# A change to a kernel

A Trainium2 kernel in Tile. Each change is traced through the code before it is run; then its result is given, and at the end why.

## The reference

~~~python
import jax, jax.numpy as jnp
from jax import lax
import numpy as np
D_MODEL = 1024
BATCH = 1
SEQ = 512
DEPTH = 2
CHUNK = 64
N_MIXERS = 2
N_CONV_LAYERS = (DEPTH + 1) // 2
N_SSD_LAYERS = DEPTH // 2
N_MOD = 6
EPS = 1e-6
SC_WIDTH = 3
M_EXPAND = 2
M_D_INNER = M_EXPAND * D_MODEL
M_HEAD_DIM = 64
M_N_HEADS = M_D_INNER // M_HEAD_DIM
M_N_GROUPS = 8
M_HEADS_PER_GROUP = M_N_HEADS // M_N_GROUPS
M_D_STATE = 128
M_CONV_WIDTH = 4
M_CONV_DIM = M_D_INNER + 2 * M_N_GROUPS * M_D_STATE
M_IN_DIM = M_D_INNER + M_CONV_DIM + M_N_HEADS
SSD_CHUNK = CHUNK
D_FF = -(-8 * D_MODEL // (3 * 256)) * 256
kernel_name = "hybrid_shortconv_ssd_streaming_trunk"
def rms_normalize(x):
    xf = x.astype(jnp.float32)
    xf = xf * lax.rsqrt(jnp.mean(xf * xf, axis=-1, keepdims=True) + EPS)
    return xf.astype(x.dtype)
def rmsnorm(x, g):
    return rms_normalize(x) * g
def causal_depthwise_conv(x, w):
    k_width = w.shape[0]
    s = x.shape[1]
    xp = jnp.pad(x, ((0, 0), (k_width - 1, 0), (0, 0)))
    y = w[0] * xp[:, 0:s]
    for k in range(1, k_width):
        y = y + w[k] * xp[:, k:k + s]
    return y
def short_conv_mixer(h, w_in, conv_w, w_out):
    b_gate, c_gate, v = jnp.split(h @ w_in, 3, axis=-1)
    u = causal_depthwise_conv(c_gate * v, conv_w)
    return (b_gate * u) @ w_out
def ssd_chunked(xh, dt, a, bm, cm):
    bsz, s, g, r, p = xh.shape
    n = bm.shape[-1]
    nc, l = s // SSD_CHUNK, SSD_CHUNK
    dtype = xh.dtype
    xdt = (xh * dt[..., None].astype(dtype)).reshape(bsz, nc, l, g, r, p)
    bm = bm.reshape(bsz, nc, l, g, n)
    cm = cm.reshape(bsz, nc, l, g, n)
    cs = jnp.cumsum((dt * a).reshape(bsz, nc, l, g, r), axis=2)
    causal = jnp.tril(jnp.ones((l, l), dtype=bool))[None, None, :, :, None, None]
    seg = cs[:, :, :, None] - cs[:, :, None]
    decay = jnp.exp(jnp.where(causal, seg, -jnp.inf)).astype(dtype)
    cb = jnp.einsum('bclgn,bcsgn->bclsg', cm, bm)
    y_diag = jnp.einsum('bclsgr,bcsgrp->bclgrp', cb[..., None] * decay, xdt)
    decay_to_end = jnp.exp(cs[:, :, -1:] - cs).astype(dtype)
    states = jnp.einsum('bclgn,bclgr,bclgrp->bcgrpn', bm, decay_to_end, xdt)
    chunk_decay = jnp.exp(cs[:, :, -1]).astype(dtype)
    def step(state, inp):
        st, dec = inp
        return state * dec[..., None, None] + st, state
    h0 = jnp.zeros((bsz, g, r, p, n), dtype)
    _, prev = lax.scan(step, h0, (jnp.moveaxis(states, 1, 0), jnp.moveaxis(chunk_decay, 1, 0)))
    prev = jnp.moveaxis(prev, 0, 1)
    y_off = jnp.einsum('bclgn,bcgrpn,bclgr->bclgrp', cm, prev, jnp.exp(cs).astype(dtype))
    return (y_diag + y_off).reshape(bsz, s, g, r, p)
def ssd_mixer(h, w_in, conv_w, conv_b, dt_bias, a_log, d_skip, norm_g, w_out):
    bsz, s, _ = h.shape
    g, r, p, n = M_N_GROUPS, M_HEADS_PER_GROUP, M_HEAD_DIM, M_D_STATE
    z, xbc, dt_raw = jnp.split(h @ w_in, [M_D_INNER, M_D_INNER + M_CONV_DIM], axis=-1)
    xbc = jax.nn.silu(causal_depthwise_conv(xbc, conv_w) + conv_b)
    xs, bm, cm = jnp.split(xbc, [M_D_INNER, M_D_INNER + g * n], axis=-1)
    xs = xs.reshape(bsz, s, g, r, p)
    bm = bm.reshape(bsz, s, g, n)
    cm = cm.reshape(bsz, s, g, n)
    dt = jax.nn.softplus(dt_raw.astype(jnp.float32) + dt_bias.astype(jnp.float32)).reshape(bsz, s, g, r)
    a = -jnp.exp(a_log.astype(jnp.float32)).reshape(g, r)
    y = ssd_chunked(xs, dt, a, bm, cm) + d_skip.reshape(g, r)[:, :, None] * xs
    y = y.reshape(bsz, s, M_D_INNER) * jax.nn.silu(z)
    y = rms_normalize(y.reshape(bsz, s, g, M_D_INNER // g)).reshape(bsz, s, M_D_INNER) * norm_g
    return y @ w_out
def swiglu_ffn(h, w_in, w_out):
    gate, up = jnp.split(h @ w_in, 2, axis=-1)
    return (jax.nn.silu(gate) * up) @ w_out
def setup_inputs(seed: int = 0) -> dict:
    key = jax.random.key(seed)
    ks = jax.random.split(key, 20)
    f32 = jnp.float32
    nrm = lambda k, shape, scale: jax.random.normal(k, shape, f32) * scale
    dt_init = jnp.exp(jax.random.uniform(ks[11], (N_SSD_LAYERS, M_N_HEADS), f32,
                                         np.log(1e-3), np.log(1e-1)))
    return {
        "x": nrm(ks[0], (BATCH, SEQ, D_MODEL), 1.0),
        "c": nrm(ks[1], (BATCH, D_MODEL), 1.0),
        "ada_w": nrm(ks[2], (D_MODEL, DEPTH * N_MOD * D_MODEL), 0.5 * D_MODEL ** -0.5),
        "ada_b": nrm(ks[3], (DEPTH * N_MOD * D_MODEL,), 0.02),
        "norm_g": 1.0 + nrm(ks[4], (DEPTH, 4, D_MODEL), 0.02),
        "a_w_in": nrm(ks[5], (N_CONV_LAYERS, D_MODEL, 3 * D_MODEL), D_MODEL ** -0.5),
        "a_conv_w": nrm(ks[6], (N_CONV_LAYERS, SC_WIDTH, D_MODEL), SC_WIDTH ** -0.5),
        "a_w_out": nrm(ks[7], (N_CONV_LAYERS, D_MODEL, D_MODEL), D_MODEL ** -0.5),
        "m_w_in": nrm(ks[8], (N_SSD_LAYERS, D_MODEL, M_IN_DIM), D_MODEL ** -0.5),
        "m_conv_w": nrm(ks[9], (N_SSD_LAYERS, M_CONV_WIDTH, M_CONV_DIM), M_CONV_WIDTH ** -0.5),
        "m_conv_b": nrm(ks[10], (N_SSD_LAYERS, M_CONV_DIM), 0.02),
        "m_dt_bias": dt_init + jnp.log(-jnp.expm1(-dt_init)),
        "m_a_log": jnp.log(jax.random.uniform(ks[12], (N_SSD_LAYERS, M_N_HEADS), f32, 1.0, 16.0)),
        "m_d": 1.0 + nrm(ks[13], (N_SSD_LAYERS, M_N_HEADS), 0.1),
        "m_norm_g": 1.0 + nrm(ks[14], (N_SSD_LAYERS, M_D_INNER), 0.02),
        "m_w_out": nrm(ks[15], (N_SSD_LAYERS, M_D_INNER, D_MODEL), M_D_INNER ** -0.5),
        "f_w_in": nrm(ks[16], (DEPTH, D_MODEL, 2 * D_FF), D_MODEL ** -0.5),
        "f_w_out": nrm(ks[17], (DEPTH, D_FF, D_MODEL), D_FF ** -0.5),
    }
def reference(x, c, ada_w, ada_b, norm_g, a_w_in, a_conv_w, a_w_out, m_w_in, m_conv_w,
              m_conv_b, m_dt_bias, m_a_log, m_d, m_norm_g, m_w_out, f_w_in, f_w_out):
    bsz = x.shape[0]
    mod = (jax.nn.silu(c) @ ada_w + ada_b).reshape(bsz, DEPTH, 2, 3, D_MODEL)
    for i in range(DEPTH):
        j = i // N_MIXERS
        shift, scale, gate = (mod[:, i, 0, k][:, None, :] for k in range(3))
        h = rmsnorm(x, norm_g[i, 0]) * (1.0 + scale) + shift
        if i % N_MIXERS == 0:
            y = short_conv_mixer(h, a_w_in[j], a_conv_w[j], a_w_out[j])
        else:
            y = ssd_mixer(h, m_w_in[j], m_conv_w[j], m_conv_b[j], m_dt_bias[j], m_a_log[j],
                          m_d[j], m_norm_g[j], m_w_out[j])
        x = x + gate * rmsnorm(y, norm_g[i, 1])
        shift, scale, gate = (mod[:, i, 1, k][:, None, :] for k in range(3))
        h = rmsnorm(x, norm_g[i, 2]) * (1.0 + scale) + shift
        y = swiglu_ffn(h, f_w_in[i], f_w_out[i])
        x = x + gate * rmsnorm(y, norm_g[i, 3])
    return x
_drawn_inputs = setup_inputs
def setup_inputs(seed=0):
    import zlib
    import numpy as np
    out = dict(_drawn_inputs(seed))
    spreads = {}
    factors = {'norm_g': 2.715, 'm_conv_b': 8.0, 'm_d': 28.264, 'm_norm_g': 42.831}
    for name, (base, spread) in spreads.items():
        noise = np.random.default_rng([zlib.crc32(name.encode()), seed]).standard_normal(out[name].shape)
        drawn = base * np.exp(spread * noise) if base else spread * noise
        out[name] = __import__('jax').numpy.asarray(drawn.astype(out[name].dtype))
    for name, factor in factors.items():
        out[name] = (out[name] * factor).astype(out[name].dtype)
    return out
~~~

## The kernel

This version passes the check below. Parts that the changes do not touch are left out, as marked.

~~~python
from contextlib import ExitStack
import concourse.bass as bass
import concourse.tile as tile
from concourse import mybir
from concourse.masks import make_identity, make_upper_triangular
from concourse._compat import with_exitstack
F32 = mybir.dt.float32
F32R = mybir.dt.float32r
AF = mybir.ActivationFunctionType
ALU = mybir.AluOpType
AX = mybir.AxisListType
PSUM = bass.MemoryType.PSUM
DRAM = bass.MemoryType.DRAM
P = 128
T = 512
D = 1024
KD = D // P
DFF = 2816
NF = DFF // P
# ... lines 20 to 39 left out
):
    nc = tc.nc
    dma = nc.sync.dma_start
# ... lines 43 to 50 left out
    hp = ctx.enter_context(tc.tile_pool(name="hp", bufs=1))
# ... lines 52 to 54 left out
        return ps.tile(list(shape), F32, tag="aux", name=name, bufs=4)
# ... lines 56 to 136 left out
    def ada_stage(j0, n, stage):
        res = []
        for b in range(2):
            c0 = b * D + j0 * P
            parts = []
            for q in range(n):
                st = stage()
                rows = slice(q * D // n, (q + 1) * D // n)
                dma(st, ada_w[rows, c0:c0 + n * P].rearrange("(k p) f -> p k f", p=P))
# ... lines 146 to 148 left out
    def ada_first(j, i, staged, cpad):
# ... lines 150 to 169 left out
        dve.tensor_reduce(sums, pa[:, 256:512].rearrange("p (b g r) -> p b g r", b=2, r=32)[:, :, :, 0],
                          axis=AX.X, op=ADD)
# ... lines 172 to 177 left out
    def load_w(srcs, nk=KD, k0=0, later=None):
        st = wst_p.tile([P, 8, 256], F32, tag="wst", name="wst")
        o = 0
        for m, c0, n in srcs:
            dma(st[:, :nk, o:o + n], m[k0 * P:(k0 + nk) * P, c0:c0 + n].rearrange("(k p) f -> p k f", p=P))
            o += n
        res = []
        for b in range(o // P):
            w = whl_p.tile([P, 2, 8, P], F32R, tag="whl", name="whl")
            sw = st[:, :nk, b * P:(b + 1) * P]
            if later is None:
                split_w(sw, w, nk)
            else:
                later.append((lambda sw=sw, w=w: act.copy(w[:, 0, :nk, :], sw),
                              lambda sw=sw, w=w: dve.tensor_tensor(w[:, 1, :nk, :], sw,
                                                                   w[:, 0, :nk, :].bitcast(F32), SUB)))
            res.append(w)
        return res
    def load_wo(m, hf, k0, nk, later=None, stage=None):
        src = m[k0 * P:(k0 + nk) * P, hf * T:(hf + 1) * T].rearrange("(k p) f -> p k f", p=P)
        if stage is None:
            st = wst_p.tile([P, 4, T], F32, tag="wst", name="wsto")
            dma(st[:, :nk, :], src)
        res = []
        for k in range(0, nk, 2):
# ... lines 203 to 205 left out
            else:
                sk = stage()
                dma(sk, src[:, k:k + 2, :])
            if later is None:
                split_w(sk, w, 2)
            else:
                later.append(lambda sk=sk, w=w: split_w(sk, w, 2))
            res += [(k0 + k, w, 0), (k0 + k + 1, w, 1)]
        return res
    def load_rows(m, hf, k0, nk, stage=None):
        src = m[k0 * P:(k0 + nk) * P, hf * T:(hf + 1) * T].rearrange("(k p) f -> p k f", p=P)
        if stage is None:
            st = wst_p.tile([P, 4, T], F32, tag="wst", name="wsto")
            dma(st[:, :nk, :], src)
            raws = [st[:, k:k + 2, :] for k in range(0, nk, 2)]
        else:
            raws = [stage() for _ in range(0, nk, 2)]
            for k, raw in enumerate(raws):
                dma(raw, src[:, 2 * k:2 * k + 2, :])
# ... lines 225 to 228 left out
        return [lambda k=k, raw=raw: split(2 * k, raw) for k, raw in enumerate(raws)]
    def load_lead(srcs, tile4, later=None):
        st = wst_p.tile([P, 8, 256], F32, tag="wst", name="wst")
        o = 0
        for m, c0, n in srcs:
            dma(st[:, :, o:o + n], m[:, c0:c0 + n].rearrange("(k p) f -> p k f", p=P))
# ... lines 235 to 239 left out
        for b in range(o // P):
            parts = [tile4([P, 2, 4, P], F32R, "whl4") for _ in range(2)]
            for i, w in enumerate(parts):
                def op(w=w, src=st[:, 4 * i:4 * i + 4, b * P:(b + 1) * P]):
                    split_w(src, w, 4)
                if later is None:
                    op()
                else:
                    later.append(op)
            res.append(parts)
        return res
    def w_at(w, hl, kk):
        return w[kk // 4][:, hl, kk % 4, :] if isinstance(w, list) else w[:, hl, kk, :]
# ... lines 253 to 263 left out
    def in_chunk(w, h):
        pst = mm_ps("ip")
        mm_chunk(pst, w, h)
        return pst
    def h_tiles():
        return [hp.tile([P, 2, T], F32R, tag=f"h{j}", name=f"h{j}") for j in range(KD)]
# ... lines 270 to 275 left out
    def put_gates(s, bank=aux_ps):
# ... lines 277 to 281 left out
        dma(gate_d[s], gr)
        yield
    def make_gg(s, gg):
        gg = gg()
        dma(gg, gate_d[s].rearrange("j p -> (j p)").partition_broadcast(P))
# ... lines 287 to 315 left out
""".split()
    LATE = 3
    def out_begin(s, w, get_act, K, gg, xn_tile, first, lead, after, stage=None, ys=None, held=None, values=(),
                  begin=0, fed=None, opens=None):
# ... lines 320 to 322 left out
        def mm_tiles(hf, ks, tiles, get=get_act):
            for k, wt, kk in ks:
                a = get(k)
                for t in tiles:
                    tk = slice(t * P, (t + 1) * P)
                    pst = ys[hf][t]
                    for i, (al, wl) in enumerate(((0, 0), (0, 1), (1, 0))):
                        pe.matmul(pst, a[:, al, tk], wt[:, wl, kk, :], start=i == 0 and k == (opens[hf][t] if opens else 0),
                                  stop=k == K - 1 and i == 2, skip_group_check=bool(held or opens))
        def pieces(hf):
            kl = K - (2, 4)[hf]
            k = begin
# ... lines 335 to 350 left out
        class Boundary:
            def __init__(self, tail):
                self.tail = tail
# ... lines 354 to 359 left out
            def cols(self, hf):
                return slice(hf * T, (hf + 1) * T)
            def m0(self, _, t):
                mm_tiles(0, self.tail[0], [t])
            def m1a(self, _, t):
                mm_tiles(1, self.tail[1][:2], [t])
            def m1b(self, _, t):
                mm_tiles(1, self.tail[1][2:], [t])
# ... lines 368 to 376 left out
            def yg_(self, hf, t):
# ... lines 378 to 380 left out
                dve.tensor_mul(self.yg[hf, t], src, gg[0][:, self.cols(hf)])
# ... lines 382 to 391 left out
            def x(self, hf, t):
                c = self.cols(hf)
                dve.scalar_tensor_tensor(xt[t][:, c], self.yg[hf, t], self.st[t]["s1"], xt[t][:, c], MUL, ADD)
                if s == 3:
                    dma(out[0, t * P:(t + 1) * P, c], xt[t][:, c])
            def x_end(self):
                for q, put in zip(HALVES, (dma_s, dma)):
# ... lines 399 to 401 left out
            def xs(self, hf, t):
# ... lines 403 to 405 left out
                src, ss = xt[t][:, self.cols(hf)], st["s4"][:, hf:hf + 1]
# ... lines 407 to 420 left out
            def xn_(self, hf, t):
                dst, src, r = self.xn[t][hf], xt[t][:, self.cols(hf)], self.st[t]["s3"]
# ... lines 423 to 462 left out
            def run(self, step):
# ... lines 464 to 468 left out
        def finish(tail=None, ws=None, hooks=()):
            if tail == ():
                return mm_tiles
            bd = Boundary(tail or [load_wo(w, 0, K - 2, 2), load_wo(w, 1, K - 4, 4)])
            if s < 3:
                bd.ws = ws or lead()
            with tc.manual_schedule(engines={PE_ENGINE, mybir.EngineType.Activation, mybir.EngineType.DVE}):
                if s == 3:
                    for t in range(4):
                        for step in "m0 sq0 b1 yg0 m1a m1b sq1 yg1 rt1 rc1 x0 x1".split()[:11 if t == 3 else None]:
                            bd.run(f"{step}_{t}")
                    bd.x_end()
                    return None
                for step in BOUNDARY:
                    bd.run(step)
# ... lines 484 to 497 left out
    class Units:
        FACTORS = {"P1": ("X", 0, "A"), "P2": ("X", 4, "B"), "P3": ("S", 0, "C"), "P4": ("Z", 4, "A"),
                   "P5": ("Y", 0, "C"), "P6": ("Y", 4, "A"), "P7": ("Z", 0, "A")}
        FIRST = ("P1", "P5", "P2")
        def __init__(self, w1, h, tq, sums_w, s_tile, raw_at, gates, raw_done, count):
            self.w1, self.h, self.tq, self.sums_w = w1, h, tq, sums_w
            self.s_tile, self.raw_at, self.gates, self.raw_done, self.count = s_tile, raw_at, gates, raw_done, count
            self.staged, self.wts, self.banks, self.outs = {}, {}, {}, {}
        def cols(self, u, f, kh=None):
            c0 = u % 2 * DFF + (4 + u // 2 * 2 + f) * P
            rows = slice(0, D) if kh is None else slice(kh * T, (kh + 1) * T)
            return self.w1[rows, c0:c0 + P].rearrange("(k p) f -> p k f", p=P)
        def fetch(self, u):
            st, sg = wst_p.tile([P, 16, P], F32, tag="wst", name="wsu"), self.sums_w[:, u % 2]
            self.staged[u] = st, sg
            if u < self.count:
                dma(sg[:, 0], self.cols(u, 1, 0))
# ... lines 515 to 521 stand in the diff
                add_(flat2(sg[:, 0]), flat2(sg[:, 1]))
            if u:
                add_(flat2(st[:, 8:12, :]), flat2(self.staged[u - 1][0][:, 0:4, :]))
        def split(self, kind, u, dst, src):
            self.wts[kind, u] = dst
            act.copy(dst[:, 0], src)
            dve.tensor_tensor(dst[:, 1], src, dst[:, 0].bitcast(F32), SUB)
        def split_x(self, u):
            self.high_x(u)
            self.low_x(u)
        def high_x(self, u):
            dst = self.wts["X", u] = whole()
            act.copy(dst[:, 0], self.staged[u][0][:, 0:8, :])
        def low_x(self, u):
            dst = self.wts["X", u]
            dve.tensor_tensor(dst[:, 1], self.staged[u][0][:, 0:8, :], dst[:, 0].bitcast(F32), SUB)
# ... lines 538 to 556 left out
        def product(self, u, q):
# ... lines 558 to 560 left out
            dst, w = self.banks[r, u][:, HALVES[0]], self.wts[kind, u]
            for k in range(4):
                for i, (wl, al) in enumerate(((0, 0), (0, 1), (1, 0))):
# ... lines 564 to 582 left out
        def c22(self, u):
            o, (lo, hi) = self.out_of(u, 1), HALVES
            dve.scalar_tensor_tensor(o[:, hi], self.banks["A", u][:, lo], -1.0, o[:, hi], MUL, SUB)
            if u % 2 == 0:
                act.activation(o[:, hi], o[:, hi], AF.Silu)
# ... lines 588 to 638 left out
    with ExitStack() as ph:
        sums_p, first_p = ExitStack(), ExitStack()
        gx = ph.enter_context(tc.tile_pool(name="gx", bufs=1, side="right", reuse_waits="tile"))
        ada_p.append(sums_p.enter_context(tc.tile_pool(name="adap", bufs=3, side="right", reuse_waits="tile")))
        actp = first_p.enter_context(tc.tile_pool(name="actp", bufs=22, reuse_waits="tile"))
# ... lines 644 to 655 left out
        h = [hp.tile([P, 2, T], F32R, tag=f"h{j}", name=f"h{j}") for j in range(4)]
# ... lines 657 to 660 left out
        xn = [hp.tile([P, D], F32, tag=f"h{4 + t}", name=f"xn{t}") for t in range(4)]
# ... lines 662 to 664 left out
        def lead_load(kp, step=2):
            st = lead_src[kp] = wst_p.tile([P, 2, 768], F32, tag="wst", name="wst_l")
            for k in range(0, 2, step):
                yield
                for i, c0 in enumerate((D, 2 * D, 0)):
                    dma(st[:, k:k + step, i * 256:(i + 1) * 256],
# ... lines 671 to 683 left out
        def rows_stat(t, cols, eng, acc):
            if eng is act:
                act.activation(xn[t][:, cols], xt[t][:, cols], AF.Square, accum_out=acc)
            else:
                dve.scalar_tensor_tensor(xn[t][:, cols], xt[t][:, cols], 1.0, xt[t][:, cols], MUL, MUL,
                                         accum_out=acc)
        def rows_scale(t, cols, eng):
            r = ss[:, t:t + 1]
            if eng is act:
                act.activation(xn[t][:, cols], xt[t][:, cols], AF.Copy, scale=r)
            else:
                dve.tensor_scalar(xn[t][:, cols], xt[t][:, cols], r, None, MUL)
# ... lines 696 to 700 left out
        def stage_cols(j0, n):
            cols = ada_stage(j0, n, lambda: actp.tile([P, 8 // n, n * P], F32, tag="a", name="ada_st0"))
            staged.extend([(q, cols) for q in range(n)])
# ... lines 704 to 715 left out
        def ffn_lead(i, tile4):
            w1 = f_w_in[i]
            return [lambda later=None, c0=c0: load_lead([(w1, c0, 256)], tile4, later) for c0 in (0, DFF, 256)]
        def all_of(loads):
            return lambda: [w for load in loads for w in load()]
        def ffn_after(i):
            return lambda: load_w([(f_w_in[i], DFF + 256, 256)])
        with tc.manual_schedule(engines={PE_ENGINE, mybir.EngineType.SP, mybir.EngineType.Activation,
                                         mybir.EngineType.DVE}):
            dma_s(rows[:8, 0, :], c.rearrange("b (r p) -> (b r) p", p=P))
            for t in range(4):
                dma(xt[t], x[0, t * P:(t + 1) * P, :])
# ... lines 728 to 736 left out
            list(lead_load(1))
# ... lines 738 to 793 left out
            def step(name):
# ... lines 795 to 797 left out
                elif name == "q7":
# ... lines 799 to 802 left out
                    h.extend([hp.tile([P, 2, T], F32R, tag=f"h{j}", name=f"h{j}") for j in range(4, KD)])
                elif kind == "A":
# ... lines 805 to 810 left out
                    if j == 4:
                        list(lead_load(3))
# ... lines 813 to 820 left out
                elif kind == "w":
# ... lines 822 to 826 left out
                    if name == "wsb1":
                        list(lead_load(2))
# ... lines 829 to 848 left out
            def ada_load():
                if quarters:
                    c0, k = quarters.pop(0)
                    st = ada_tile()
                    dma(st.rearrange("p a b -> p (a b)"), ada_w[k * P:(k + 1) * P, c0:c0 + D])
# ... lines 854 to 867 left out
            def load_pair(p):
                jp, kind = 2 + p // 3 * 2, (1, 2, 0)[p % 3]
                ws.extend(load_w([(w_in0, kind * D + jp * P, 256)], later=splits))
# ... lines 871 to 923 left out
            def w_prep(i):
                w = w_c[i] = whl_p.tile([P, 2, 2, T], F32R, tag="whl", name="whlo")
                for p in range(2):
                    src = b_(PRODUCTS[i][1], p)
                    act.copy(w[:, 0, p, :], src)
                    dve.tensor_tensor(w[:, 1, p, :], src, w[:, 0, p, :].bitcast(F32), SUB)
            def a_prep(i):
                a = a_c[i] = tile4([P, 2, 2, 256], F32R, "ao")
                for p in range(2):
                    src = a_(PRODUCTS[i][2], p)
                    act.copy(a[:, 0, p, :], src)
                    dve.tensor_tensor(a[:, 1, p, :], src, a[:, 0, p, :].bitcast(F32), SUB)
# ... lines 936 to 981 left out
            tiles = []
# ... lines 983 to 1044 left out
                pool.tensor_tensor(b_("b11", p), b_("b22", p), b_("b11", p), SUB)
# ... lines 1046 to 1063 left out
            tail = [load_wo(w_out0, 0, KD - 2, 2, todo[3], ada_tile)]
# ... lines 1065 to 1076 left out
                dve.tensor_add(bank("D", t), bank("D", t), less[:, t, :])
# ... lines 1078 to 1091 left out
        s_first.append(ffp.tile([P, 2, 4, P], F32R, tag="ffy", name="wss"))
# ... lines 1093 to 1136 left out
        def up(f, pst):
            g = gates[f]
            if f < NS:
                dve.tensor_mul(raw[f // 4][:, f % 4, :], pst, g)
                raw_done(f)
                return
            a = acts[f] = ff_tile(f)
            dve.tensor_mul(g, pst, g)
            act.copy(a[:, 0, :], g)
            lows.append(lambda: dve.tensor_tensor(a[:, 1, :], g, a[:, 0, :].bitcast(F32), SUB))
# ... lines 1147 to 1188 left out
        at = {item: q for q, item in enumerate(seq)}
# ... lines 1190 to 1196 left out
        def w_prep(item):
            w = w_of[item] = whl_p.tile([P, 2, 2, T], F32R, tag="whl", name="whlo")
            if item[0] == "p":
                split_w(plain[item[1:3]], w, 2)
                return
            (i, p), _ = tiles_s[item[1]]
            name = PRODUCTS[i][1]
            if p not in w4 and name[2] == "1":
                todo_w = [(slice(0, 2), wx[p // 2][:, :, int(name[1]) - 1, :])]
            else:
                todo_w = [(q, b_(name, p + q)) for q in range(2)]
            for sl, src in todo_w:
                act.copy(w[:, 0, sl, :], src)
                dve.tensor_tensor(w[:, 1, sl, :], src, w[:, 0, sl, :].bitcast(F32), SUB)
        def a_prep(item):
            if item[0] == "p":
                return
            a = a_of[item] = ao_p[0].tile([P, 2, 2, 256], F32R, tag="ao", name="ao")
            (i, p), _ = tiles_s[item[1]]
            src = a_(PRODUCTS[i][2], p, 2)
            act.copy(a[:, 0], src)
            dve.tensor_tensor(a[:, 1], src, a[:, 0].bitcast(F32), SUB)
            if i == 0:
                dve.tensor_tensor(a_("a11", p, 2), a_("s1", p, 2), a_("a11", p, 2), SUB)
            elif i == 1:
                dve.tensor_add(a_("a12", p, 2), a_("a12", p, 2), a_("a11", p, 2))
# ... lines 1223 to 1256 left out
                    dve.tensor_tensor(b_("b11", p), b_("b22", p), b_("b11", p), SUB)
        with tc.manual_schedule(engines={PE_ENGINE, mybir.EngineType.SP, mybir.EngineType.Activation,
                                         mybir.EngineType.DVE, mybir.EngineType.Pool}):
            part_of = Units(f_w_in[0], h, tq, sums_w, s_tile, lambda f: raw[f // 4][:, f % 4, :], gates,
# ... lines 1261 to 1362 left out
            tiles = [in_chunk(un.wts["X", UN1], h)]
# ... lines 1364 to 1379 left out
            tiles = {k0 - 1: tiles[1]}
            last = 2 * NF - 7
# ... lines 1382 to 1397 left out
            for k in range(k0, last + 1):
# ... lines 1399 to 1419 left out
                if k == last - 1:
                    assert next(madds, 0) == 0 and not ada_sets and not quarters
                    sums_p.close()
                    ph.enter_context(tc.tile_pool(name="gap", bufs=1, side="right", reuse_waits="tile")).tile(
# ... lines 1424 to 1426 left out
                    gotp = ph.enter_context(tc.tile_pool(name="gotp", bufs=1, side="right", reuse_waits="tile"))
                    c22 = gotp.tile([P, 2, T], F32, tag="c22", name="c22")
# ... lines 1429 to 1510 left out
    with ExitStack() as ph:
# ... lines 1512 to 1594 left out
        class Group:
# ... lines 1596 to 1604 left out
            def weights(self, i):
                g, later = self.g, self.later
                if i == 0:
                    self.wx = load_w([(wm_in, DIN + g * 256, 256)], later=later)
                elif i == 1:
                    self.wbc = load_w([(wm_in, 2 * DIN + g * P, P), (wm_in, 2 * DIN + D + g * P, P)],
                                      later=later)
# ... lines 1612 to 1792 left out
        def late(n):
# ... lines 1794 to 1800 left out
        def y_act(k):
            if k in split:
                return split[k]
            if k < 12:
                a = hp.tile([P, 2, T], F32R, tag=f"h{k - 4}", name="ys")
# ... lines 1806 to 1818 left out
        parts = out_begin(2, wm_out, y_act, 16, gg2, lambda: (xn_half(), xn_half()), "mm", None, ffn_after(1),
                          ys=ys_out, begin=2 * NPS, fed=rows_1,
                          opens=[[-1, -1, 2 * NPS, 2 * NPS], [-1] * 4])
        rows_w, w_of, a_of, pair_s = [], {}, {}, {}
        def w_rows():
            for k in range(2 * NPS):
                rows_w.append(hp.tile([P, D], F32, tag=f"x{k}", name="wrow"))
                dma(rows_w[k], wm_out[k * P:(k + 1) * P, :])
            for p in range(NPS):
                add_(b_("b12", p), b_("b11", p))
# ... lines 1829 to 1834 left out
        def w_prep(i):
            w = w_of[i] = whl_p.tile([P, 2, 2, T], F32R, tag="whl", name="whlo")
            for p in range(NPS):
                src = b_(PRODUCTS[i][1], p)
                act.copy(w[:, 0, p, :], src)
                dve.tensor_tensor(w[:, 1, p, :], src, w[:, 0, p, :].bitcast(F32), SUB)
        def a_prep(i, tile):
            a = a_of[i] = tile([P, 2, NPS, 256], F32R, "ao")
            for p in range(NPS):
                src = a_(PRODUCTS[i][2], p)
                act.copy(a[:, 0, p, :], src)
                dve.tensor_tensor(a[:, 1, p, :], src, a[:, 0, p, :].bitcast(F32), SUB)
        def ys_tile(shape, dtype, name):
            return ysp.tile(shape, dtype, tag="ys", name=name)
        def product(i):
            r = PRODUCTS[i][0]
            for sub in range(2):
                bank, tk = ys_out["ABCD".index(r) // 2][{"A": 2, "B": 0, "C": 0, "D": 2}[r] + sub], \
                    slice(sub * P, (sub + 1) * P)
                for p in range(NPS):
                    for k, (al, wl) in enumerate(((0, 0), (0, 1), (1, 0))):
# ... lines 1856 to 1862 left out
        with tc.manual_schedule(engines={PE_ENGINE, mybir.EngineType.Activation, mybir.EngineType.DVE}):
            cur, nxt, nn = Group(0), Group(1), Group(2)
            nxt.weights(0)
            for t in range(4):
                dma(x_d[t], xt[t])
# ... lines 1868 to 1876 left out
            nxt.later[1][0]()
            next(dts)
            nxt.later[1][1]()
# ... lines 1880 to 1899 left out
            nxt.later[2][0]()
            next(convs[2])
            nxt.later[2][1]()
# ... lines 1903 to 1912 left out
            late(1)
# ... lines 1914 to 1923 left out
            late(1)
# ... lines 1925 to 1944 left out
            for g in range(1, NG - 1):
# ... lines 1946 to 1951 left out
                late(6 if g < 5 else 5)
                nxt.later[3][0]()
# ... lines 1954 to 1957 left out
                nxt.later[3][1]()
                nxt.weights(2)
                nxt.later[4][0]()
# ... lines 1961 to 1969 left out
                nxt.later[4][1]()
                nxt.later[5][0]()
# ... lines 1972 to 1979 left out
                if nn:
                    nn.weights(0)
                    nn.later[0][0]()
# ... lines 1983 to 1987 left out
                nxt.later[5][1]()
# ... lines 1989 to 1991 left out
                if nn:
                    nn.later[0][1]()
# ... lines 1994 to 1998 left out
                else:
                    ys_out[0] = [mm_ps(f"y0{t}") for t in range(2)]
                    w_prep(1)
                    a_prep(1, ys_tile)
# ... lines 2003 to 2039 left out
            w_prep(3)
            a_prep(3, ys_tile)
            w_prep(0)
            cur.step_cc()
            next(parts[0])
            a_prep(0, ys_tile)
# ... lines 2046 to 2060 left out
            w_prep(2)
            a_prep(2, ys_tile)
            for p in range(NPS):
                dve.tensor_add(b_("b22", p), b_("b22", p), b_("b12", p))
                add_(b_("b21", p), b_("b22", p))
# ... lines 2066 to 2074 left out
            w_prep(4)
            a_prep(4, ys_tile)
# ... lines 2077 to 2091 left out
            for p in range(NPS):
                dve.tensor_tensor(b_("b11", p), b_("b22", p), b_("b11", p), SUB)
            w_prep(5)
            a_prep(5, ys_tile)
# ... lines 2096 to 2099 left out
            w_prep(6)
            a_prep(6, ys_tile)
# ... lines 2102 to 2106 left out
            for t in range(4):
                xt[t] = hp.tile([P, D], F32, tag=f"x{t}", name=f"x{t}")
# ... lines 2109 to 2116 left out
                dve.tensor_add(out_bank("D", t), out_bank("D", t), less[:, t, :])
            tail = [ends[0][0]()]
# ... lines 2119 to 2125 left out
            tail.append([w for part in ends[1] for w in part()])
            for op in todo[4:]:
                op()
            begun = parts[2](tail, leads)
    with ExitStack() as ph:
# ... lines 2131 to 2133 left out
        w1, w2 = f_w_in[1], f_w_out[1]
        NP = NF // 2
# ... lines 2136 to 2138 left out
        raw = fb.tile([P, NF, T], F32, tag="raw", name="raw")
        s1t = fb.tile([P, NP, 256], F32, tag="s1t", name="s1t")
        units = [(0, 1), (2, 3)] + [(p,) for p in range(4, NP)]
        unit_of = {p: i for i, u in enumerate(units) for p in u}
        rows_of = {}
        def w2_rows(p, n=1):
            return w2[2 * p * P:(2 * p + 2 * n) * P, :].rearrange("(i c p) f -> p i c f", p=P, c=2)
        def w2_tile(i):
            n = len(units[i])
            if i < 3:
                t = fb.tile([P, n, 2, D], F32, tag=f"w2t{i}", name=f"w2t{i}")
            else:
                t = wst_p.tile([P, 1, 2, D], F32, tag="wst", name="w2s")
            rows_of[i] = (t[:, :, 0, :], t[:, :, 1, :])
        def w2_load(i, *names):
            u = units[i]
            for name in names:
                r, c = int(name[1]) - 1, int(name[2]) - 1
                dma(b_(i, name), w2_rows(u[0], len(u))[:, :, r, c * T:(c + 1) * T])
        def b_(i, name, q=None):
            t = rows_of[i][int(name[1]) - 1][:, :, slice(0, T) if name[2] == "1" else slice(T, D)]
# ... lines 2160 to 2162 left out
                return s1t[:, p:p + n, :]
            c = int(name[2]) - 1
            v = raw[:, 2 * p:2 * (p + n), :].rearrange("p (i c) t -> p i c t", c=2)
            return v[:, :, c, slice(0, 256) if name[1] == "1" else slice(256, T)]
# ... lines 2167 to 2172 stand in the diff
                p, n = f // 2 - 1, 2
            elif f == NF - 1:
                p, n = f // 2, 1
            else:
# ... lines 2177 to 2179 left out
        def s13(n=1):
            for op in pending[:n]:
                op()
            del pending[:n]
# ... lines 2184 to 2190 stand in the diff
        split_x, split_y, split_z, split_s = part_of.split_x, part_of.split_y, part_of.split_z, part_of.split_s
        sum_y, sum_s, wts = part_of.sum_y, part_of.sum_s, part_of.wts
# ... lines 2193 to 2204 stand in the diff
                steps[:2 * NP] = first_runs
            parts += [steps[k:k + 2] for k in range(0, len(steps), 2)]
        NT = len(parts)
        w_of, a_of = {}, {}
        def w_prep(n):
            w = whl_p.tile([P, 2, 2, T], F32R, tag="whl", name="whlo")
            part = parts[n]
            us = {unit_of[p] for _, p in part}
            if len(us) == 1 and len(part) == 2 and part[0][0] == part[1][0]:
                todo = [(slice(0, 2), b_(us.pop(), PRODUCTS[part[0][0]][1]))]
            else:
                todo = [(slice(q, q + 1), b_(unit_of[p], PRODUCTS[i][1])[:, units[unit_of[p]].index(p):][:, :1])
                        for q, (i, p) in enumerate(part)]
            for sl, srcw in todo:
                act.copy(w[:, 0, sl, :], srcw)
                dve.tensor_tensor(w[:, 1, sl, :], srcw, w[:, 0, sl, :].bitcast(F32), SUB)
            w_of[n] = w
        def a_prep(n):
            a = fo.tile([P, 2, 2, 256], F32R, tag="ao", name="ao")
            part = parts[n]
            if len(part) == 2 and part[0][0] == part[1][0] and part[1][1] == part[0][1] + 1:
                todo = [(slice(0, 2), part[0], 2)]
            else:
                todo = [(slice(q, q + 1), st, 1) for q, st in enumerate(part)]
            for sl, (i, p), m in todo:
                srca = a_(PRODUCTS[i][2], p, m)
                act.copy(a[:, 0, sl, :], srca)
                dve.tensor_tensor(a[:, 1, sl, :], srca, a[:, 0, sl, :].bitcast(F32), SUB)
            for _, (i, p), m in todo:
                if i == 0:
                    dve.tensor_tensor(a_("a11", p, m), a_("s1", p, m), a_("a11", p, m), SUB)
                elif i == 1:
                    dve.tensor_add(a_("a12", p, m), a_("a12", p, m), a_("a11", p, m))
            a_of[n] = a
        bank = {}
        def products(tiles):
            for sub in range(2):
                for n in tiles:
                    for q, (i, p) in enumerate(parts[n]):
                        r = PRODUCTS[i][0]
                        if r not in bank:
                            bank[r] = [(mm_ps if r == "C" else aux_ps)(f"c{r}{t}") for t in range(2)]
                        first = i == {"A": 0, "B": 1, "C": 2, "D": 3}[r] and p == turns[i][0]
                        last = p == turns[i][-1]
                        w, a, tk = w_of[n], a_of[n], slice(sub * P, (sub + 1) * P)
                        for k, (hl, al) in enumerate(((0, 0), (1, 0), (0, 1))):
                            pe.matmul(bank[r][sub], a[:, al, q, tk], w[:, hl, q, :],
                                      start=first and k == 0, stop=last and k == 2, skip_group_check=True)
        with tc.manual_schedule(engines={PE_ENGINE, mybir.EngineType.SP, mybir.EngineType.Activation,
                                         mybir.EngineType.DVE, mybir.EngineType.Pool}):
            def t1(i):
                add_(b_(i, "b12"), b_(i, "b11"))
            def t3(p):
                i = unit_of[p]
                q = units[i].index(p)
                dve.tensor_tensor(b_(i, "b11", q), b_(i, "b22", q), b_(i, "b11", q), SUB)
            def t2_(i):
                add_(b_(i, "b22"), b_(i, "b12"))
            def t4(i):
                add_(b_(i, "b21"), b_(i, "b22"))
# ... lines 2265 to 2282 left out
            for b, k in enumerate(vs.half):
# ... lines 2284 to 2288 left out
            for b, k in enumerate(vs.half):
# ... lines 2290 to 2298 left out
            acc = in_chunk(more[0], h)
            up(0, lead_ps[2])
            split_y(0)
            up(1, lead_ps[3])
            acc2 = in_chunk(more[1], h)
            sum_s(0)
            split_s(0)
            up(2, acc)
            t_four(0)
            for u in range(UN):
                v = u - 1
                last = u == UN - 1
# ... lines 2311 to 2326 stand in the diff
                product(u, "P5")
# ... lines 2328 to 2348 stand in the diff
                keep(u, "A", 0, HI)
# ... lines 2350 to 2397 stand in the diff
            gg = (spare["gg0"], spare["gg1"])
            got = {}
            def square(t, part, src):
                act.activation(spare["junk"], src, AF.Square, accum_out=st[t]["s2"][:, part:part + 1])
# ... lines 2402 to 2409 left out
            def x_new(t, hf, yg, parts=(FULL,), puts=(dma,)):
                for c, put in zip(parts, puts):
                    cx = slice(hf * T + c.start, hf * T + c.stop)
                    dve.scalar_tensor_tensor(xt[t][:, cx], yg[:, c], st[t]["s1"], xt[t][:, cx], MUL, ADD)
# ... lines 2414 to 2420 stand in the diff
                        dve.tensor_add(got["11", t], got["11", t], bank["B"][t])
                    elif n == 16:
                        got["12", t] = t2("c12")
                        act.copy(got["12", t], bank["C"][t])
# ... lines 2425 to 2442 left out
                        square(2 + t, 0, got["22", t])
                        mean(2 + t)
                        gated(got["12", t], 1, got["12", t])
                        x_new(t, 0, got["11", t])
# ... lines 2447 to 2453 stand in the diff
                    if n == 8 + u[-1] // 2:
                        t2_(i)
                    if n == 19 + i:
                        t4(i)
                for p in {26: (), 27: (), 28: (NP - 2,), 29: (NP - 1,)}.get(n, (n - 17,)):
# ... lines 2459 to 2465 stand in the diff
                    products([n + 1])
                    behind(n + 1)
                elif n < 34 and n not in (27, 33):
                    behind(n)
                if n == 26:
                    for hf in range(2):
# ... lines 2472 to 2478 stand in the diff
            products(range(NT - 3, NT))
            for t in range(2):
                square(2 + t, 1, bank["A"][t])
# ... lines 2482 to 2486 left out
                else:
# ... lines 2488 to 2492 left out
                    x_new(3, 0, yg, HALVES, (dma, dma_s))
                    dma(out[0, 3 * P:4 * P, cx], xt[3][:, cx])
# ... lines 2495 to 2497 left out
def kernel(**inputs):
# ... lines 2499 to 2509 left out
    for i, (shape, dtype) in enumerate(_OUTS):
# ... lines 2511 to 2517 left out
~~~

## The check

Each version is built for the chip and then run in the instruction-level simulator with its race detector on. The run must end, and the outputs must be finite and agree with the reference within bounds. A version can fail by a data race, a semaphore race, a deadlock, NaN or inf, wrong values, a read of memory that it has not written, or a refusal by the build. The simulator fills memory that was never written with NaN and refuses most reads of bytes that still belong to an earlier tile. Tile gives a tile its slot at its first write; tiles of one tag take their slots in the order in which the code first writes them, while other ready work may be reordered; a deadlock over slots is found when the kernel is built.

## Change 1, to the kernel above

~~~diff
--- before.py
+++ after.py
@@ -515,7 +515,8 @@
                 dma(sg[:, 1], self.cols(u, 1, 1))
             if u:
                 dma(st[:, 8:12, :], self.cols(u - 1, 1, 0))
-            dma(st[:, 0:8, :], self.cols(u, 0))
+            if 4 + u // 2 * 2 < NF:
+                dma(st[:, 0:8, :], self.cols(u, 0))
             if u:
                 dma(st[:, 12:16, :], self.cols(u - 1, 1, 1))
             if u < self.count:
@@ -2167,6 +2168,12 @@
         def gate(f, pst):
             gates[f] = t2("g")
             act.activation(gates[f], pst, AF.Silu)
+        def w2_rows_at(*those):
+            for i in those:
+                rows_of[i] = [hp.tile([P, 1, D], F32, tag=f"h{2 * (i - 5) + r}", name="w2h") for r in range(2)]
+            for name in ("b11", "b21"):
+                for i in those:
+                    w2_load(i, name)
         pending = []
         def raw_done(f):
             if f % 4 == 3:
@@ -2184,7 +2191,7 @@
         def up(f, pst):
             dve.tensor_mul(raw[:, f, :], pst, gates[f])
             raw_done(f)
-        UN = 17
+        UN = 18
         part_of = Units(w1, h, tq, sums_w, lambda u: fo.tile([P, 2, 4, P], F32R, tag="ao", name="wss"),
                         lambda f: raw[:, f, :], gates, raw_done, UN)
         fetch, product, keep = part_of.fetch, part_of.product, part_of.keep
@@ -2193,12 +2200,12 @@
         c11, c12, c21, c22 = part_of.c11, part_of.c12, part_of.c21, part_of.c22
         even = list(range(NP))
         odd = [4, 0, 1, 2, 3] + list(range(5, NP))
-        turns = [odd if i in (1, 3) else even for i in range(7)]
+        begin = [4, 5, 7, 8, 6, 0, 1, 9, 10, 2, 3]
+        turns = [begin if i < 2 else odd if i == 3 else even for i in range(7)]
         parts = []
-        first_runs = [(0, 0), (0, 1), (1, 0), (1, 1), (0, 4), (1, 4)]
-        rest_p = [2, 3] + list(range(5, NP))
-        first_runs += [(0, p) for p in rest_p] + [(1, p) for p in rest_p]
-        turns[1] = [0, 1, 4] + rest_p
+        first_runs = []
+        for run in ((4, 5), (7, 8), (6,), (0, 1), (9, 10), (2, 3)):
+            first_runs += [(i, p) for i in (0, 1) for p in run]
         for run in ((0, 1, 2, 3, 4), (5,), (6,)):
             steps = [(i, p) for i in run for p in turns[i]]
             if 0 in run:
@@ -2311,16 +2318,25 @@
                 if u + 2 <= UN:
                     fetch(u + 2)
                 elif last:
-                    tail = []
-                    n12 = load_w([(w1, DFF + 21 * P, P)], later=tail)
+                    for i in (2, 3):
+                        w2_tile(i)
+                        w2_load(i, "b11")
+                    for i in (2, 3):
+                        w2_load(i, "b21")
                 product(u, "P1")
-                part_of.high_x(u + 1)
+                if last:
+                    w2_rows_at(5, 6)
+                    for i in (2, 3):
+                        w2_load(i, "b22", "b12")
+                else:
+                    part_of.high_x(u + 1)
                 if u:
                     c12(v)
                 else:
                     t_four(1)
                     up(3, acc2)
-                part_of.low_x(u + 1)
+                if not last:
+                    part_of.low_x(u + 1)
                 if u:
                     product(v, "P7")
                 keep(u, "A", 0, LO)
@@ -2328,21 +2344,30 @@
                 if u:
                     c22(v)
                     s13()
+                if last:
+                    s13()
+                    a_prep(0)
                 product(u, "P2")
                 keep(u, "C", 1, HI)
                 if u:
                     product(v, "P4")
                 c11(u)
+                if last:
+                    w_prep(0)
                 split_z(u)
-                if not last:
+                if last:
+                    w2_tile(4)
+                    w2_load(4, "b11", "b21")
+                else:
                     sum_y(u + 1)
                     sum_s(u + 1)
                 product(u, "P6")
                 if u:
                     c21(v)
                 if last:
-                    for op in tail[0]:
-                        op()
+                    w2_tile(0)
+                    w2_load(0, "b11", "b21")
+                    a_prep(1)
                 else:
                     split_y(u + 1)
                 product(u, "P3")
@@ -2350,48 +2375,23 @@
                 if not last:
                     split_s(u + 1)
             u = UN - 1
-            w2_tile(0)
-            w2_load(0, "b11", "b21")
-            w2_tile(2)
-            w2_load(2, "b11", "b21", "b22", "b12")
-            w2_load(0, "b22", "b12")
-            w2_tile(3)
-            w2_load(3, "b11")
+            w2_rows_at(7, 8)
             product(u, "P7")
+            c22(u)
             c12(u)
-            tiles = [in_chunk(wts["X", UN], h)]
-            c22(u)
-            a_prep(0)
-            w_prep(0)
-            up(20, tiles[0])
+            w_prep(1)
+            w_prep(2)
+            products([0])
             product(u, "P4")
             w2_tile(1)
-            w2_load(1, "b11")
-            w2_tile(4)
-            w2_load(4, "b11")
-            w2_load(1, "b21")
-            tiles.append(in_chunk(n12[0], h))
+            w2_load(1, "b11", "b21")
+            for i in (0, 1, *range(4, len(units))):
+                w2_load(i, "b22", "b12")
             c21(u)
             s13(2)
-            a_prep(1)
-            w_prep(1)
-            up(21, tiles[1])
-            s13(2)
-            ht = [hp.tile([P, 1, D], F32, tag=f"h{j}", name=f"w2h{j}") for j in range(KD)]
-            for i in range(5, len(units)):
-                rows_of[i] = (ht[2 * (i - 5)], ht[2 * (i - 5) + 1])
-            late = range(5, len(units))
-            for i in late:
-                w2_load(i, "b11")
-            w2_load(3, "b21")
-            w2_load(4, "b21")
-            for i in late:
-                w2_load(i, "b21")
-            for i in (1, 3, 4, *late):
-                w2_load(i, "b22", "b12")
-            for n in (2, 3):
-                w_prep(n)
             a_prep(2)
+            w_prep(3)
+            a_prep(3)
             st = [{"s2": small(2), "s1": small(1), "b1": small(1)} for _ in range(4)]
             spare = {n: rows_of[i][0][:, 0, T:] for n, i in
                      (("junk", 3), ("gg0", 5), ("gg1", 6), ("c22_0", 7), ("c22_1", 8))}
@@ -2414,7 +2414,7 @@
                     put(out[0, t * P:(t + 1) * P, cx], xt[t][:, cx])
             def behind(n):
                 for t in range(2):
-                    if n == 6:
+                    if n == 9:
                         got["11", t] = t2("c11")
                         act.copy(got["11", t], bank["A"][t])
                     elif n == 10:
@@ -2447,7 +2447,7 @@
                     elif n == 36:
                         gated(got["22", t], 1, got["22", t])
                         x_new(t, 1, got["12", t])
-                for q, i in enumerate((0, 2, 1, *range(3, len(units)))):
+                for q, i in enumerate((2, 3, 0, 1, *range(4, len(units)))):
                     if n == q // 2 + 1:
                         t1(i)
                 for i, u in enumerate(units):
@@ -2459,7 +2459,7 @@
                     if 0 <= p < NP:
                         t3(turns[5][p])
             for n in range(NT - 3):
-                if n not in (27, 33):
+                if n not in (0, 27, 33):
                     products([n])
                 if n in (26, 32):
                     behind(n)
@@ -2472,7 +2472,7 @@
                         dma(gg[hf], gate_d[3, 4 * hf:4 * hf + 4].rearrange("j p -> (j p)").partition_broadcast(P))
                 if n + 4 < NT:
                     w_prep(n + 4)
-                if n + 3 < NT:
+                if n and n + 3 < NT:
                     a_prep(n + 3)
                 if n >= 34:
                     behind(n)
~~~

### Trace

1. Hunks in order.
- `fetch`: the load of `st[:, 0:8, :]` (tag "wst") becomes conditional on `4 + u // 2 * 2 < NF`.
- New `w2_rows_at`: hp tiles with tags h{2(i-5)+r}, loading b11 and b21.
- `UN` goes from 17 to 18.
- `turns` and `first_runs` get a new order.
- The last trip of the unit loop drops X(u+1) and the n12 load. It gains w2 loads, an extra `s13()`, a_prep(0), w_prep(0) and a_prep(1).
- The tail drops the chunks for f = 20 and 21, swaps c22 and c12, and moves products([0]) before P4.
- `behind` copies bank A at 9 instead of 6. The `t1` order changes, and the loop skips products 0 and a_prep(3).

2. Do the columns of unit 17 exist? `c0 = u % 2 * DFF + (4 + u // 2 * 2 + f) * P`. For u=16 this is gate f 20 and 21; for u=17 it is up f 20 and 21. The end is (22+22)*128 = 2*DFF, so it is in bounds. Unit 17 thus replaces the old dense f=20, 21 chunks, and every f in 4..21 is produced once.

3. fetch(18) is called at u=16. 4+18=22 is not below 22, so st[:, 0:8] stays unwritten. Who reads it?
- `high_x(u+1)` and `low_x(u+1)` are skipped on the last trip, as are sum_y, sum_s, split_y and split_s for 18.
- In fetch(18), `dma(st[:, 8:12, :], self.cols(u - 1, 1, 0))` and the 12:16 load still run.
- The add reads `self.staged[u - 1][0][:, 0:4, :]`, that is staged[17]. It was written because 4+16=20 < 22.
- sg is not loaded for 18, since `u < self.count` is false.

No printed line reads the hole. For layer 0 the guard is true while UN1 is at most 17. UN1 is not printed, but `in_chunk(un.wts["X", UN1], h)` needs a real column there.

4. Loads of w2. The unit map is p4→2, p5→3, p6→4, p7..10→5..8.
- Units 2 and 3 get b11, b21, then b22 and b12.
- Unit 4 gets b11 and b21, and unit 0 the same.
- Units 5..8 get b11 and b21 through w2_rows_at, with tags h0..h3 and h4..h7.
- Unit 1 gets b11 and b21.
- `for i in (0, 1, *range(4, len(units)))` gives the remaining b22 and b12.

All four names of all nine units are loaded once. The views match `b_`: rows_of[i] is two [P,1,D] tiles, as before.

5. Can the h0..h3 tags be taken after P1(17)? The new tile's first write waits for every reader of the old one. FACTORS gives P1 chunk offset 0 and P2 and P4 offset 4. The sources inside `product` (558 to 560) are left out. Read as the Winograd form, the raw reads are h0..3 in P1 and h4..7 in P2 and P3, with the sums in tq. Even a later reader only makes SP wait. Does anything on that reader's path need a DMA behind this one?
- The unit products of 17 need only fetch(17) and fetch(18), issued earlier.
- a_prep(0) and a_prep(1) read raw.
- w_prep(0) reads b11 of units 2 and 3, issued before w2_rows_at(5, 6).

No cycle there.

6. The h4..h7 rows wait for P3(17). On PE, P3 stands before products([0]), which needs w0 and a0. ACT and DVE reach c22, c12, w_prep(1) (b21 of 2 and 3) and w_prep(2) (b11 of 5 and 6, in h0..h3). None sits behind rows 7 and 8 on SP. That chain also runs forward.

7. Rotating tiles. fo's bufs is left out. The order is S16, S17, a0, a1, a2, a3. The old loop holds n+1..n+3 live, so it uses three slots. With three, a1 needs P3(16), a2 needs P3(17) and a3 needs products([0]); all are earlier on PE.
For whl the old loop keeps w_{n+1}..w_{n+4}. Here w0, Z17, w1 and w2 are live, and w3 needs w0, freed by products([0]) before `w_prep(3)`. X17 ends with P2 and Y17 with P6.
For wst, w2s of unit 3 stands where fetch(19) would, and that of unit 4 comes after split_z(17), the expected last reader of staged[18]. Its body is left out.

8. PSUM for the early products([0]). bank["A"] takes two aux tiles of four. After c22 and c12 only unit 17's A bank should still be open, because P4 must accumulate into it. That leaves at least two aux slots. The new tiles are separate banks, so their `start` cannot clear A(17).

9. c22 before c12. c22 reads banks A lo after P7 and writes o[:, hi] of out (u,1), which came from keep C 1 HI. c12 is left out; keep(u, "A", 0, HI) suggests it finishes out (u,0). P4 follows both, so A is read before it changes.

10. New step order: (0,4)(0,5) | (1,4)(1,5) | (0,7)(0,8) | (1,7)(1,8) | (0,6)(1,6) | (0,0)(0,1) | (1,0)(1,1) | (0,9)(0,10) | (1,9)(1,10) | (0,2)(0,3) | (1,2)(1,3). That is 22 = 2*NP steps, the length of the replaced slice. Each i=0 precedes its i=1, so `a12 + a11` sees the updated a11. In part 4 both sources are copied before the update loop, which runs i=0 first. In w_prep part 4, us={4} but the products differ, so the else branch reads b11 and b21 correctly.
`first` is p == turns[i][0] = 4 for i 0 and 1, the step issued first in banks A and B.

11. Is bank A complete at behind(9)? The last i=0 steps are in part 9, and behind(9) follows products([9]). Bank B ends in part 10 and is added at 10. Later products of bank A begin at part 11 or after, so P1 alone is copied.

12. Are s1 and s3 ready before a11 is overwritten? p 4,5 come from f=11, long finished. p 8 comes from f=19 (unit 15): c21(15) is in trip 16, and the two `s13()` of trip 17 drain two pending ops. p 10 comes from f=21: after c21(17), `s13(2)` drains it, and a_prep(7) runs at n=4. a_prep(2) for p 7,8 is after all those drains.

13. Prep indices: w 0..3 before the loop, then n+4. a 0..3 before it, then n+3 from n=1. products skips 0. Nothing is missing or doubled.

14. t1 runs at n=1..5 in the new order. Product 2 starts at part 11, whose w_prep is at n=7. For unit 0, t1 is at n=2 and t2_ at n=8. t3 starts at n=17, after every b11 prep of product 0 (the last is w_prep(9), at n=5). t4 starts at 19. All orderings hold.

15. Weighing: no fault follows from printed lines. The riskiest new access is the reuse of h0..h3 while unit 17 still runs. The tile release covers its data order, and the early issue of the unit 2 and 3 b11 and b21 loads closes the cycle question. The remaining doubt is slot counts and the hidden bodies of c12 and split_z. The forecast is a pass.

Verdict before the run: it passes the check (chance of passing: 82 in 100).

### Result

The version passed the check. It also gave the right result on a Trainium2 chip.

## Why change 1 passed

A near version gave wrong values:

~~~text
output 0 (1, 512, 1024): relative error 9.052e-02 (under 2e-2 is asked for); farthest at (0, 134, 223): 1.2252557277679443 for -2.1163079738616943
~~~

From that version to this one:

~~~diff
--- before.py
+++ after.py
@@ -2345,4 +2345,7 @@
                     c22(v)
                     s13()
+                if last:
+                    s13()
+                    a_prep(0)
                 product(u, "P2")
                 keep(u, "C", 1, HI)
@@ -2350,11 +2353,10 @@
                     product(v, "P4")
                 c11(u)
+                if last:
+                    w_prep(0)
                 split_z(u)
                 if last:
                     w2_tile(4)
                     w2_load(4, "b11", "b21")
-                    s13()
-                    a_prep(0)
-                    w_prep(0)
                 else:
                     sum_y(u + 1)
@@ -2367,5 +2369,4 @@
                     w2_load(0, "b11", "b21")
                     a_prep(1)
-                    w_prep(1)
                 else:
                     split_y(u + 1)
@@ -2377,6 +2378,7 @@
             w2_rows_at(7, 8)
             product(u, "P7")
+            c22(u)
             c12(u)
-            c22(u)
+            w_prep(1)
             w_prep(2)
             products([0])
@@ -2390,4 +2392,5 @@
             a_prep(2)
             w_prep(3)
+            a_prep(3)
             st = [{"s2": small(2), "s1": small(1), "b1": small(1)} for _ in range(4)]
             spare = {n: rows_of[i][0][:, 0, T:] for n, i in
@@ -2412,5 +2415,5 @@
             def behind(n):
                 for t in range(2):
-                    if n == 6:
+                    if n == 9:
                         got["11", t] = t2("c11")
                         act.copy(got["11", t], bank["A"][t])
@@ -2470,5 +2473,5 @@
                 if n + 4 < NT:
                     w_prep(n + 4)
-                if n + 3 < NT:
+                if n and n + 3 < NT:
                     a_prep(n + 3)
                 if n >= 34:
~~~

The easiest place to break is the copy of bank A in the middle of its accumulation. The code decides the rule: `act.copy(got["11", t], bank["A"][t])` must come after every product 0 matmul and before bank A takes anything else.

The old order put product 0 in parts 0, 2 and 3 to 6, so `if n == 6:` was exact. The new `first_runs` interleaves products 0 and 1. Product 0 now sits in parts 0, 2, 4, 5, 7 and 9, and product 1 ends in part 10. `if n == 9:` copies after part 9, and bank B is added at 10. The next product starts at part 11.

The near version had `if n == 6:`. Its copy lacked p = 9, 10, 2 and 3 of product 0. Values stayed finite but wrong, with relative error 9.052e-02. The farthest point, (0, 134, 223), is in token block t = 1 and the left 512 columns, exactly where `x_new(t, 0, got["11", t])` writes. That the other moved lines were harmless is likely; no run isolates them.

The trace in hindsight. The forecast was right. Step 11 decided it, on the part list of step 10: product 0 ends in part 9, the copy is at 9, and bank B is added at 10. The recount agrees.



Left-out lines or guesses carried step 5 (which h tiles each product reads), step 7 (the slot counts of fo and whl, and the last reader of staged[18]), step 8 (which aux banks are open) and step 9 (the body of c12). The pass settles that this build has no slot deadlock or refused read; it does not prove those guesses about the left-out lines. The separate chip run gave the right result too.

To carry over. When a change reorders the steps that accumulate into a PSUM bank, list the parts again and check that each copy keyed to a part number still falls after the last contributing part and before the bank's next product.
